# A change to a kernel

A Trainium2 kernel in raw Bass. Each change is traced through the code before it is run; then its result is given, and at the end why.

## The inputs

From the reference program:

~~~python
D_MODEL = 1024
BATCH = 1
SEQ = 512
DEPTH = 2
CHUNK = 64
N_MIXERS = 2
N_A = (DEPTH + 1) // 2
N_B = DEPTH // 2
D_RNN = D_MODEL
RG_BLOCKS = 4
RG_BW = D_RNN // RG_BLOCKS
CONV_W = 4
RG_C = 8.0
SB_HEADS = 16
SB_HEAD_DIM = D_MODEL // SB_HEADS
Q_BLOCK = 128
D_FF = int(math.ceil(8 * D_MODEL / 3 / 256) * 256)
RMS_EPS = 1e-6
DEPTH_2 = 1
GRID_W = 64
HEAD_DIM = 64
NA_HEADS = 8
NA_KH_MAX = 8
NA_KW = 16
NA_QBLK = 16
NA_BAND = 2 * NA_KW
NA_W = NA_HEADS * HEAD_DIM
GQA_HEADS = 8
GQA_KV_HEADS = 2
GQA_QBLK = 128
ROPE_THETA = 10000.0
GQA_Q_W = GQA_HEADS * HEAD_DIM
GQA_KV_W = GQA_KV_HEADS * HEAD_DIM
MEM_TOKENS = 256
MEM_HEADS = 4
MEM_HEAD_DIM = 128
MEM_W = MEM_HEADS * MEM_HEAD_DIM
N_BRANCH = 3
BRANCH_WIDTH = 512
GATE_W = N_BRANCH * D_MODEL
IN_W = 3 * NA_W + GQA_Q_W + 2 * GQA_KV_W + MEM_W + GATE_W
N_EXPERTS = 16
EC_CAPACITY_FACTOR = 2
D_FF_EXPERT = 1024
LN_EPS = 1e-5
DN_ALPHA = (2 * DEPTH_2) ** 0.25
DN_BETA = (8 * DEPTH_2) ** -0.25
NEG_INF = -1e30
def setup_inputs(seed=0):
    out = dict(first_inputs(seed))
    for name, value in second_inputs(seed + 1).items():
        if name != "x":
            out[name + "_2"] = value
    return out
def setup_inputs(seed=0):
    import zlib
    import numpy as np
    out = dict(_drawn_inputs(seed))
    spreads = {}
    factors = {'norm_mix_g': 2.92,
     'a_b_r': 8.0,
     'a_b_i': 8.0,
     'b_gate_2': 8.0,
     'na_rpb_2': 29.273,
     'gqa_q_gain_2': 8.0,
     'gqa_k_gain_2': 8.0,
     'ln2_b_2': 2.75}
    for name, (base, spread) in spreads.items():
        noise = np.random.default_rng([zlib.crc32(name.encode()), seed]).standard_normal(out[name].shape)
        drawn = base * np.exp(spread * noise) if base else spread * noise
        out[name] = __import__('jax').numpy.asarray(drawn.astype(out[name].dtype))
    for name, factor in factors.items():
        out[name] = (out[name] * factor).astype(out[name].dtype)
    return out
~~~

## The kernel

This version passes the check below. Parts that the changes do not touch are left out, as marked.

~~~python
import math
from collections import namedtuple
from contextlib import ExitStack
import numpy as np
import concourse.bass as bass
from concourse import mybir
F = mybir.dt.float32
R = mybir.dt.float32r
B16 = mybir.dt.bfloat16
ALU = mybir.AluOpType
ACT = mybir.ActivationFunctionType
AX = mybir.AxisListType
T = 512
D = 1024
DC = 8
# ... lines 16 to 18 left out
RMS_EPS = 1e-6
LN_EPS = 1e-5
NRAW = 6
NSPL = 3
AHEAD = 2
NE = 16
# ... lines 25 to 30 stand in the diff
_at = 0
for _n, _w in (("gmix", 16), ("gffn", 16), ("gfin", 8), ("cw", 32), ("cb", 8), ("br", 8), ("bi", 8),
               ("lam", 8), ("bg", 24), ("qg", 1), ("kg", 1), ("l1g", 8), ("l1b", 8), ("l2g", 8),
               ("l2b", 8), ("eps", 2)):
    VEC[_n] = _at
    _at += _w
NVEC = _at
CST = {}
_at = 0
for _n, _w in (("ident", 128), ("ones", 128), ("bones", 128), ("anti", 128), ("tri", 128), ("nmask", 128),
               ("swap", 128), ("cos", 512), ("sin", 512), ("mask", 768), ("iota", 64)):
    CST[_n] = _at
# ... lines 43 to 45 left out
OFF = (0, 512, 1024, 896)
WID = (512, 384, 256, 128)
# ... lines 48 to 51 left out
    def did(self, *event):
        self.n += self.step
        self.at[event] = self.n
        return self.sem, self.step
# ... lines 56 to 61 left out
class Order:
    def __init__(self):
        self.steps, self.units, self.groups = [], [], {}
        self.bank, self.before = {}, {}
        self.free, self.freed = list(range(8)), {}
    def add(self, *step):
        self.steps.append(step)
    def claim(self, *key):
        b = self.free.pop(0)
        self.bank[key], self.before[key] = b, self.freed.get(b)
    def release(self, key, signal, *event):
        b = self.bank[key]
        assert b not in self.free
        self.freed[b] = (signal, event)
        self.free.append(b)
# ... lines 77 to 81 left out
    def group(self, key, units, rhs, fresh=False, n=T, k0=0):
# ... lines 83 to 94 left out
    def lin(self, key, units, rhs, fresh=False, n=T, k0=0):
        self.group(key, units, rhs, fresh, n, k0)
        self.tiles(key, 0, self.groups[key].total)
    def lin_steps(self, key, units, rhs, done, fresh=False, n=T, size=4):
# ... lines 99 to 105 left out
    def last(self, key):
        return "g", *key
# ... lines 108 to 144 left out
        key = ("out", 0, c, "last") if last else ("out", 0, c)
# ... lines 146 to 250 left out
def add_x(o, key, c, mul=1.0):
# ... lines 252 to 328 left out
        o.freed[b] = ("soft", ("t", DC - 1, b // 3))
    o.only(0, 1, 2, 3, 4, 5, 6, 7)
    for c in range(DC):
        key = ("out", 1, c)
# ... lines 333 to 357 left out
        o.bank[key], o.before[key] = b, obank[b]
# ... lines 359 to 572 left out
        o.freed[b] = obank[b]
# ... lines 574 to 578 left out
    for tb in range(4):
# ... lines 580 to 589 left out
def experts_order(o, us):
# ... lines 591 to 617 left out
    o.claim("warm")
# ... lines 619 to 623 left out
    o.release(("lg",), "route", "lg")
    o.claim("aft")
    o.add("turn_af")
    o.add("warm", 58)
    o.release(("warm",), "ex", "warm")
    o.add("topk")
    o.release(("aft",), "route", "out", 0)
    o.claim("pot")
    o.add("places")
    o.release(("pot",), "route", "po")
    def gather(q, d):
        o.claim("ga", q, d)
        o.add("gather", q, d)
        o.release(("ga", q, d), "xs", q, d)
    def scatter(i, *tbs):
        for tb in tbs:
            for h in range(2):
# ... lines 641 to 646 stand in the diff
        o.add("carry", tb)
    for i in range(8):
        q = i // 2
        for n in range(4):
            o.claim("h", i, n)
        if i == 0:
# ... lines 653 to 655 left out
        for k in range(8):
            if i % 2 and i < 7:
                gather(q + 1, k)
            o.add("up", i, k)
            if i == 0 and k + 2 < 8:
                gather(0, k + 2)
            if i == 7 and 1 <= k < 5:
                scatter(6, k - 1)
# ... lines 664 to 675 stand in the diff
            o.claim("gw", q)
            o.add("slot_gates", q)
            o.release(("gw", q), "xs", "gw", q)
            for j in range(2):
                o.claim("gt", "e", q, j)
# ... lines 681 to 684 left out
        for half in range(2):
            o.claim("ht", i, half)
            o.add("h_turn", i, half)
            o.release(("ht", i, half), "turn", "ht", i, half)
        for n in range(2):
            o.claim("y", i, n)
# ... lines 691 to 697 left out
    for tb in range(4):
# ... lines 699 to 717 left out
    for tb in range(4):
# ... lines 719 to 732 left out
def program(nc, I, OUT, plan, stop=None):
    o = whole_order()
    S = {}
    with ExitStack() as ctx:
        def sb(name, shape, dt=F, cx=None):
            return (cx or ctx).enter_context(nc.sbuf_tensor(name, shape, dt))
        def signal(name, step=1):
            S[name] = Signal(ctx.enter_context(nc.semaphore("s_" + name)), plan[name] if plan is not None else None, step)
            return S[name]
        PS = ctx.enter_context(nc.psum_tensor("PS", [128, 8, 512], F))
        X = sb("X", [128, DC, T])
        V = sb("V", [128, NVEC])
        C = sb("C", [128, NCST])
        LC = sb("LC", [128, 16])
# ... lines 747 to 749 left out
        SM = sb("SM", [128, 16])
# ... lines 751 to 794 left out
        ZP = [sb(f"ZP{i}", [128, 1280], F, ph) for i in range(2)]
# ... lines 796 to 839 left out
        XL = sb("XL", [128, 4, D], R, px)
        early = [sb(f"SL{i}", [128, 2048], F, px) for i in range(3)]
        XH = sb("XH", [128, 4, D], R, px)
# ... lines 843 to 850 left out
        pa = ExitStack()
        once = [sb("SL15", [128, 2048], F, pa)]
        pa.close()
        HG = sb("HG", [128, D], F, px)
        HT = sb("HT", [128, DC, 128], F, px)
        late = [sb(f"SL{i}", [128, 2048], F, px) for i in (10, 11)]
# ... lines 857 to 870 stand in the diff
        GA = sb("GA", [128, 8], F, px)
        T8 = sb("T8", [16, 8], F, px)
        IR = sb("IR", [128, 128], R, px)
        px.close()
        d_vec, d_cst, d_out = signal("d_vec", 16), signal("d_cst", 16), signal("d_out", 16)
        d_x = [signal(f"d_x{i}", 16) for i in range(DC)]
# ... lines 877 to 890 stand in the diff
            return C[:, CST[n] + a:CST[n] + a + w]
        ident, ones, bones, anti = cst("ident"), cst("ones"), cst("bones"), cst("anti")
        MF = AT[:, :, :].rearrange("p a (b n) -> p (a b) n", n=256)
        MMH = YP[1][:, 0, :, :].rearrange("p a (b n) -> p (a b) n", n=256)
        MML = YP[1][:, 1, :, :].rearrange("p a (b n) -> p (a b) n", n=256)
        NQ = [AT[:, 2 - 2 * i:4 - 2 * i, :] for i in range(2)]
# ... lines 897 to 901 left out
        def rows(tb, h):
            return X[:, 4 * h:4 * h + 4, 128 * tb:128 * tb + 128]
        def bank(*key):
            return PS[:, o.bank[key], :]
# ... lines 906 to 909 left out
        def window(cb, t):
            return t.rearrange("p (r w) -> p r w", r=8)[:, :, BAND[cb]:BAND[cb] + 32]
        def heads_bank(h):
            return PS[:, 3 * h:3 * h + 3, :].rearrange("p a b -> p (a b)")
        def freed(*key):
# ... lines 915 to 924 stand in the diff
                    loads.append((I["wgu"][2 * i + e2, 128 * k:128 * k + 128, :], False))
            for k in range(4):
                for e2 in range(2):
                    loads.append((I["wdn"][2 * i + e2, 256 * k:256 * k + 256, :].rearrange("(a p) n -> p a n", p=128), True))
        def sp_program(e):
            e.dma_start(V[:, :], I["vec"]).then_inc(*d_vec.did())
            for u, (name, idx, nt) in enumerate(units):
# ... lines 932 to 938 left out
                elif name == "wout" and isinstance(idx[0], slice):
                    src = src.rearrange("c p a n -> p c a n")
                dst = RAW[u % NRAW][:, 0:nt * 128]
                dst = (dst.rearrange("p (c a b) -> p c a b", c=4, a=2) if name == "wout" and isinstance(idx[0], slice)
                       else dst.rearrange("p (a b) -> p a b", a=nt))
                e.dma_start(dst, src).then_inc(*d_raw[u % NRAW].did(u))
            for i, (src, two) in enumerate(loads):
                j = slot(i)
                if i == 0:
                    e.wait_ge(*lin(*o.last(("br", 0, DC - 1))))
                elif i == 7:
# ... lines 950 to 958 stand in the diff
                e.wait_ge(*(lnx("out", c) if c % 2 == 0 else ln("out", c)))
                e.dma_start(OUT[c], X[:, c, :]).then_inc(*d_out.did(c))
            e.wait_ge(*d_out(DC - 1))
        def pool_program(e):
            e.memset(WM[:, :].bitcast(F), 1.0).then_inc(*pool.did("warm"))
# ... lines 964 to 966 left out
            for kind, *a in o.steps:
# ... lines 968 to 981 left out
                elif kind == "m2_consts":
                    e.wait_ge(*xup("d", 1, 1, DC - 1))
# ... lines 984 to 997 left out
                elif kind == "na_mask":
                    c, cb = a
                    f = BAND[cb] - 16 * cb + 16
                    if c:
                        e.wait_ge(*tr("nt", c - 1, cb))
# ... lines 1003 to 1012 left out
                elif kind == "x_turn":
                    tb, = a
                    e.wait_ge(*tr("xt", tb, 1))
                    e.wait_ge(*hi("xh", tb))
                    e.tensor_tensor(XL[:, tb, :], XF[:, tb, :], XH[:, tb, :].bitcast(F), ALU.subtract).then_inc(
                        *xnl.did(tb))
                elif kind == "branch" and a[0] == 1:
                    _, d = a
                    e.wait_ge(*gated("br", 1, d))
                    e.tensor_tensor(ACC[:, d, :], ACC[:, d, :], GX[:, d % 2, :], ALU.add).then_inc(*acc.did(1, d))
        def pool_norm(e, n, c):
            e.wait_ge(*sq(n, c))
            if c == 0:
                e.tensor_copy(SA[:, :], SQ[:, 0, :]).then_inc(*sa.did(n, 0))
            else:
                e.wait_ge(*sa(n, c - 1))
                e.tensor_tensor(SA[:, :], SA[:, :], SQ[:, c % 2, :], ALU.add).then_inc(*sa.did(n, c))
        def x_ready(e, n, c):
            if n == 0:
                e.wait_ge(*d_x[c]())
            else:
                e.wait_ge(*xup(*((None, ("out", 0, c) if c > 3 else ("out", 0, c, "last"), ("d", 0, 1, c), ("out", 1, c) if c % 2 else ("out", 1, c, "last"),
                                  ("d", 1, 1, c))[n])))
        def act_split(e, u):
            n = units[u][2] * 128
            e.wait_ge(*d_raw[u % NRAW](u))
            if u >= NSPL:
                e.wait_ge(*lin("u", u - NSPL))
            e.activation(WH[u % NSPL][:, 0:n], RAW[u % NRAW][:, 0:n], ACT.Copy).then_inc(*whs.did("u", u))
# ... lines 1042 to 1047 left out
        def act_turn(e, key, dst, n):
            e.wait_ge(*tr(*key))
            e.activation(dst, bank(*key)[:, 0:128 * n].rearrange("p (j q) -> p j q", j=n), ACT.Copy).then_inc(
                *turn.did(*key))
        def act_program(e):
            for c in range(DC):
                e.dma_start(X[:, c, :], I["x"][:, c, :]).then_inc(*d_x[c].did())
            for kind, *a in o.steps:
# ... lines 1056 to 1081 left out
                elif kind == "taps":
# ... lines 1083 to 1087 left out
                    e.activation(XC[s][:, :], XB[p][:, 4:T + 4], ACT.Identity, bias=vec("cb", c),
                                 scale=vec("cw", 24 + c)).then_inc(*gate.did("tap", c))
# ... lines 1090 to 1103 left out
                elif kind == "sigmoid":
# ... lines 1105 to 1108 left out
                    e.activation(RI[p][:, w, :], bank("ri", n, p, w), ACT.Sigmoid,
                                 bias=vec(("br", "bi")[w], 2 * n + p)).then_inc(*gate.did("ri", n, p, w))
# ... lines 1111 to 1160 left out
                elif kind == "turn_w":
                    c, p = a
                    e.wait_ge(*tr("w", c, p))
                    e.activation(WT[p][:, :], heads_bank(p)[:, 0:1280], ACT.Copy).then_inc(*soft.did("t", c, p))
                elif kind == "heads":
                    c, = a
                    e.wait_ge(*att("val", c))
                    e.activation(OH[:, c, :], bank("val", c), ACT.Copy).then_inc(*hi.did("o", c))
                elif kind == "mem_halves":
                    e.wait_ge(*d_mem())
                    for c in range(DC):
                        e.activation(MMH[:, c, :], MF[:, c, :], ACT.Copy).then_inc(*hi.did("mem", c))
                elif kind == "gate2":
# ... lines 1174 to 1176 left out
                    e.activation(G, G, ACT.Tanh, bias=HB[:, 8 * g + d:8 * g + d + 1], scale=0.5).then_inc(*gate.did("g", g, d))
# ... lines 1178 to 1186 left out
                elif kind == "mem_values":
                    h, = a
                    e.wait_ge(*att("mo", h))
                    e.activation(YP[0][:, 0, h, :], bank("mo", h), ACT.Copy).then_inc(*hi.did("b", 8 + h))
# ... lines 1191 to 1194 left out
                elif kind == "rope_b":
                    name, = a
                    e.wait_ge(*red("rope", name))
                    e.activation(ST[:, :], bank("rope_n", name), ACT.Sqrt, bias=vec("eps", 0), scale=1.0 / 64).then_inc(
                        *root.did("rope", name))
                elif kind == "gqa_score":
# ... lines 1201 to 1203 left out
                    for y in range(2):
                        if 4 * c + u >= 2:
                            e.wait_ge(*tr("gt2", *divmod(4 * c + u - 2, 4), y))
                        e.activation(PG[2 * k + y][:, :], bank("gs", c, u, y), ACT.Exp, bias=SM[:, 8 * k + 2 + y:8 * k + 3 + y],
                                     scale=0.125, accum_out=SM[:, 8 * k + 4 + y:8 * k + 5 + y]).then_inc(
# ... lines 1209 to 1215 left out
                elif kind == "gqa_values":
                    c, u = a
                    if u == 3:
                        e.wait_ge(*att("go", c, 3))
                        e.activation(YP[1][:, 0, c, :], bank("go", c), ACT.Copy).then_inc(*hi.did("b", 4 + c))
# ... lines 1221 to 1234 left out
                elif kind == "na_values":
                    c, u = a
                    if u == 3:
                        e.wait_ge(*att("no", c, 3))
                        e.activation(by_row(YP[0][:, 0, c, :]), by_column(bank("no", c)), ACT.Copy).then_inc(*hi.did("b", c))
                elif kind == "merged":
                    d, = a
                    e.wait_ge(*gated("acc", d))
                    e.activation(GH[:, d, :], ACC[:, d, :], ACT.Copy, scale=0.5).then_inc(*hi.did("g", d))
                elif kind == "stat":
                    n, tb = a
                    e.wait_ge(*ln("var", n, tb))
                    e.activation(SD[:, 0, tb:tb + 1], MV[:, tb, 1:2], ACT.Sqrt, bias=vec("eps", 1)).then_inc(
                        *lnx.did("sd", n, tb))
                elif kind == "norm":
                    n, tb = a
                    e.wait_ge(*ln("shift", n, tb))
                    e.activation(XF[:, tb, 0:512], bank(("mix", "fin")[n], tb, 0), ACT.Identity,
                                 bias=SD[:, 2, tb:tb + 1], scale=SD[:, 1, tb:tb + 1]).then_inc(*lnx.did("x", n, tb))
                    if n and tb < 3:
                        e.activation(XF[:, tb, 512:1024], bank("fin", tb, 1), ACT.Identity, bias=SD[:, 2, tb:tb + 1],
                                     scale=SD[:, 1, tb:tb + 1]).then_inc(*lnx.did("x", 1, tb, 1))
                elif kind == "x_turn":
                    tb, = a
                    e.wait_ge(*tr("xt", tb, 0))
                    e.activation(rows(tb, 0), bank("xt", tb, 0).rearrange("p (c t) -> p c t", c=4), ACT.Copy).then_inc(
# ... lines 1261 to 1264 left out
                    e.activation(XH[:, tb, :], XF[:, tb, :], ACT.Copy).then_inc(*hi.did("xh", tb))
                elif kind == "affinity":
                    e.wait_ge(*route("sub"))
                    e.activation(AF[:, :], AF[:, :], ACT.Exp).then_inc(*prob.did("route"))
                elif kind == "silu":
                    i, n = a
# ... lines 1271 to 1276 stand in the diff
                    if q:
                        e.wait_ge(*ex("sc", 2 * (q - 1) + j, 3, 1))
                    e.wait_ge(*tr("gt", "e", q, j))
                    e.activation(GT[j][:, :], bank("gt", "e", q, j), ACT.Copy).then_inc(*turn.did("gt", q, j))
                elif kind == "h_turn":
                    i, half = a
                    act_turn(e, ("ht", i, half), HT[:, 4 * half:4 * half + 4, :], 4)
                elif kind == "y_out":
                    i, n = a
                    e.wait_ge(*ex("y", i))
                    e.wait_ge(*xs("gw", i // 2))
                    if i:
# ... lines 1289 to 1298 stand in the diff
                                     ACT.Copy).then_inc(*hi.did("sum", tb, h))
                elif kind == "out" and a[0] % 2 == 0:
                    c, = a
                    e.wait_ge(*tr("ot", c))
                    e.activation(X[:, c, :], bank("ot", c), ACT.Identity, bias=vec("l2b", c), scale=vec("l2g", c)).then_inc(
                        *lnx.did("out", c))
# ... lines 1305 to 1309 left out
        def dve_low(e, dst, src, high, *event):
            e.wait_ge(*hi(*event))
            e.tensor_tensor(dst, src, high.bitcast(F), ALU.subtract).then_inc(*lo.did(*event))
        def dve_scaled(e, dst, src, done, event, m=1.0, r=None):
            r = RS[:, 0:T] if r is None else r
            e.wait_ge(*lin(*done))
# ... lines 1316 to 1320 left out
        def dve_softmax_max(e, key, Sc, k, scale):
            m, nm = SM[:, 4 * k:4 * k + 1], SM[:, 4 * k + 1:4 * k + 2]
            if Sc is not None:
                e.wait_ge(*att(*key))
                e.tensor_reduce(m, Sc, AX.X, ALU.max).then_inc(*masked.did(*key))
            e.wait_ge(*masked(*key))
            e.tensor_scalar(nm, m, -scale, None, ALU.mult).then_inc(*smax.did("m", *key))
# ... lines 1328 to 1333 left out
        def dve_program(e):
            for kind, *a in o.steps:
# ... lines 1336 to 1339 left out
                elif kind == "low":
                    n, c = a
                    name, i = NORMS[n]
                    e.wait_ge(*hi("h", n, c))
# ... lines 1344 to 1376 left out
                elif kind == "lam" and a[0] == 1:
                    lam = V[:, VEC["lam"]:VEC["lam"] + 8]
                    e.tensor_scalar(LC[:, 0:8], lam, 0.0, 8.0, ALU.min, ALU.mult).then_inc(*conv.did("lam", 0))
# ... lines 1380 to 1384 left out
                    e.tensor_scalar(LC[:, 8:16], LC[:, 0:8], -1.0, None, ALU.mult).then_inc(*conv.did("lam"))
                elif kind == "gelu_in":
                    n, p = a
                    dve_scaled(e, GG[p][:, :], bank("gt", 2 * n + p), o.last(("gt", 2 * n + p)), ("gt", 2 * n + p))
# ... lines 1389 to 1404 left out
                        e.wait_ge(*conv("h", n, p))
                        e.wait_ge(*gate("gelu", n, p))
                        e.tensor_tensor(t, t, GG[p][:, :], ALU.mult).then_inc(*conv.did("y", n, p))
                elif kind == "scan_out":
                    n, = a
                    for p in range(2):
# ... lines 1411 to 1419 stand in the diff
                        e.scalar_tensor_tensor(out=X[:, c, :], in0=bank(*key), scalar=m, in1=X[:, c, :], op0=ALU.mult,
                                               op1=ALU.add).then_inc(*xup.did(*key))
                elif kind == "swiglu":
                    l, half, f = a
                    z, i = f % 2, half * FH + f
                    dve_scaled(e, G1[l][:, z, :], bank("g", l, i), o.last(("g", l, i)), ("g", l, i))
                    dve_scaled(e, U1[l][:, z, :], bank("u", l, i), o.last(("u", l, i)), ("u", l, i))
# ... lines 1427 to 1430 left out
                elif kind == "sb_consts":
                    e.tensor_copy(IB[:, 0:128], ident).then_inc(*stick.did("ident"))
                    e.tensor_copy(IB[:, 128:256], cst("nmask")).then_inc(*stick.did("consts"))
                elif kind == "qkv":
                    c, i = a
                    dve_scaled(e, QK[c % 2][:, i, :], bank("qkv", c, i), o.last(("qkv", c, i)), ("qkv", c, i),
                               0.125 if i == 0 else 1.0)
                elif kind == "vn":
                    c, = a
                    e.wait_ge(*tr("vn", c))
                    e.tensor_copy(VN[c % 2][:, :], bank("vn", c)).then_inc(*turned.did("vn", c))
                elif kind == "stick":
                    c, p = a
                    e.wait_ge(*soft("p", c, p))
                    for i in range(4):
                        back = ZP[p][:, OFF[3 - i]:OFF[3 - i] + WID[3 - i]][:, ::-1]
# ... lines 1447 to 1456 left out
                elif kind == "m2_consts":
# ... lines 1458 to 1468 left out
                    e.tensor_scalar(LC[:, 0:8], V[:, VEC["gfin"]:VEC["gfin"] + 8], ALPHA, None, ALU.mult).then_inc(
                        *gated.did("gfin"))
                elif kind == "final_x":
# ... lines 1472 to 1474 left out
                    e.scalar_tensor_tensor(out=X[:, c, :], in0=X[:, c, :], scalar=LC[:, c:c + 1], in1=RS[:, :],
                                           op0=ALU.mult, op1=ALU.mult).then_inc(*xup.did("final", c))
# ... lines 1477 to 1484 left out
                elif kind == "mk":
                    h, = a
                    e.wait_ge(*lin(*o.last(("mk", h))))
                    e.tensor_copy(MKV[:, h, 0, :], bank("mk", h)[:, 0:256]).then_inc(*scaled.did("mk", h))
                elif kind == "mv":
                    h, = a
                    e.wait_ge(*lin(*o.last(("mv", h))))
                    if h >= 2:
                        e.wait_ge(*tr("mvn", h - 2))
                    e.tensor_copy(VT[:, h % 2, :], bank("mv", h)[:, 0:256]).then_inc(*scaled.did("mv", h))
                elif kind == "natural":
                    key, = a
                    e.wait_ge(*tr(*key))
# ... lines 1498 to 1504 left out
                elif kind == "gate2":
                    g, d = a
                    G = ACC[:, d, :] if g == 2 else GX[:, d % 2, :]
                    if g == 1 and d >= 2:
                        e.wait_ge(*acc(1, d - 2))
                    elif g == 0 and d < 2:
                        e.wait_ge(*acc(1, d + 6))
                    dve_scaled(e, G, bank("gate", g, d), o.last(("gate", g, d)), ("gate", g, d))
                elif kind == "branch":
# ... lines 1514 to 1516 left out
                    e.wait_ge(*lin(*o.last(("br", g, d))))
                    e.scalar_tensor_tensor(out=G, in0=G, scalar=1.0, in1=bank("br", g, d), op0=ALU.add,
                                           op1=ALU.mult).then_inc(*gated.did("br", g, d))
                    if g == 0:
                        e.wait_ge(*gated("br", g, d))
                        e.wait_ge(*acc(1, d))
                        e.tensor_tensor(ACC[:, d, :], ACC[:, d, :], G, ALU.add).then_inc(*gated.did("acc", d))
# ... lines 1524 to 1622 left out
                elif kind == "stat":
                    n, tb = a
                    if n == 0:
                        e.wait_ge(*lin("mix", tb))
                    for h in range(2):
                        if n:
                            e.wait_ge(*ex("sc", 7, tb, h))
# ... lines 1630 to 1644 left out
                elif kind == "x_turn":
                    tb, = a
                    e.wait_ge(*tr("xt", tb, 1))
                    e.tensor_copy(rows(tb, 1), bank("xt", tb, 1).rearrange("p (c t) -> p c t", c=4)).then_inc(
                        *route.did("xt", tb))
                elif kind == "affinity":
                    lg = AF[:, :].rearrange("p (a e) -> p a e", a=4)
                    m4, bc = SM[:, 0:4], SM[:, 0:4].unsqueeze(2).to_broadcast([128, 4, 16])
                    e.wait_ge(*ex("lg", 3))
                    e.tensor_tensor(lg, bank("lg")[:, 0:64].rearrange("p (a e) -> p a e", a=4),
                                    LB[:, :].unsqueeze(1).to_broadcast([128, 4, 16]), ALU.add).then_inc(*route.did("lg"))
                    e.wait_ge(*route("lg"))
                    e.tensor_reduce(m4, lg, AX.X, ALU.max).then_inc(*route.did("max"))
                    e.wait_ge(*route("max"))
                    e.tensor_tensor(lg, lg, bc, ALU.subtract).then_inc(*route.did("sub"))
                    e.wait_ge(*prob("route"))
                    e.tensor_reduce(m4, lg, AX.X, ALU.add).then_inc(*route.did("sum"))
                    e.wait_ge(*route("sum"))
                    e.reciprocal(m4, m4).then_inc(*route.did("div"))
                    e.wait_ge(*route("div"))
                    e.tensor_tensor(lg, lg, bc, ALU.mult).then_inc(*route.did("af"))
                elif kind == "topk":
                    e.wait_ge(*tr("aft"))
# ... lines 1668 to 1682 left out
                elif kind == "places":
                    e.wait_ge(*tr("pot"))
                    e.tensor_copy(PO[:, :], bank("pot")[:, 0:64]).then_inc(*route.did("po"))
                    e.wait_ge(*route("po"))
                elif kind == "one_hot":
                    q, = a
                    if q:
                        e.wait_ge(*tr("gt", "e", q - 1, 1))
                    io = cst("iota", 0, 64).unsqueeze(1).unsqueeze(1).to_broadcast([128, 4, 4, CAP])
                    po = PO[:, :].rearrange("p (t e) -> p t e", t=4)[:, :, 4 * q:4 * q + 4].unsqueeze(3)
                    e.tensor_tensor(PE[:, :, :].rearrange("p t (e c) -> p t e c", e=4), io,
                                    po.to_broadcast([128, 4, 4, CAP]), ALU.is_equal).then_inc(*xs.did("hot", q))
                elif kind == "gather":
                    q, d = a
                    e.wait_ge(*ex("ga", q, d))
                    if q:
                        e.wait_ge(*ex("w", 12 * (2 * q - 1) + d))
                    e.tensor_scalar(XS[:, d, :], bank("ga", q, d)[:, 0:256], vec("l1g", d), vec("l1b", d), ALU.mult,
                                    ALU.add).then_inc(*xs.did(q, d))
                elif kind == "silu":
                    i, n = a
                    hg = HG[:, 512 * n:512 * n + 512]
                    e.wait_ge(*silu(i, n))
                    e.tensor_tensor(hg, hg, bank("h", i, 2 + n), ALU.mult).then_inc(*mul.did(i, n))
                elif kind == "slot_gates":
# ... lines 1708 to 1723 stand in the diff
                    e.wait_ge(*ex("sc", i, tb, h))
                    if i == 0:
                        e.tensor_copy(y, new).then_inc(*xup.did("sc", i, tb, h))
                    else:
                        e.tensor_tensor(y, y, new, ALU.add).then_inc(*xup.did("sc", i, tb, h))
                elif kind == "y_out":
                    i, n = a
                    e.wait_ge(*hi("y2", i, n))
                    e.scalar_tensor_tensor(out=YOL[:, 512 * n:512 * n + 512], in0=bank("y", i, n), scalar=GA[:, i:i + 1],
                                           in1=YOH[:, 512 * n:512 * n + 512].bitcast(F), op0=ALU.mult,
                                           op1=ALU.subtract).then_inc(*lo.did("y2", i, n))
                elif kind == "halves":
                    tb, = a
                    for h in range(2):
                        half = slice(512 * h, 512 * h + 512)
                        dve_low(e, XL[:, tb, half].rearrange("p (c t) -> p c t", c=4), rows(tb, h),
                                XH[:, tb, half].rearrange("p (c t) -> p c t", c=4), "sum", tb, h)
                elif kind == "out" and a[0] % 2:
                    c, = a
                    e.wait_ge(*tr("ot", c))
                    e.tensor_scalar(X[:, c, :], bank("ot", c), vec("l2g", c), vec("l2b", c), ALU.mult, ALU.add).then_inc(
                        *ln.did("out", c))
        def pe_tiles(e, key, k0, k1):
            g, k = o.groups[key], 0
            out = bank(*key)[:, 0:g.n]
            for u, first, nt, ends in g.units:
                wh, wl = WH[u % NSPL], WL[u % NSPL]
                for t in range(nt):
                    if k0 <= k < k1:
# ... lines 1753 to 1761 left out
                        if t == nt - 1 and ends:
                            m.then_inc(*lin.did("u", u))
                            if k == g.total - 1:
                                lin.also("g", *key)
                        elif k == g.total - 1:
                            m.then_inc(*lin.did("g", *key))
# ... lines 1768 to 1797 left out
        def pe_turn(e, key, parts):
            for j, src in enumerate(parts):
                m = e.transpose(bank(*key)[:, 128 * j:128 * j + 128], src, ident)
                if j == len(parts) - 1:
                    m.then_inc(*tr.did(*key))
        def pe_program(e):
            for kind, *a in o.steps:
# ... lines 1805 to 1811 left out
                elif kind == "rest":
# ... lines 1813 to 1819 left out
                    e.wait_ge(*(sa(n, 7) if n else summed(7)))
# ... lines 1821 to 1857 left out
                elif kind == "scores":
                    c, before = a
# ... lines 1860 to 2012 left out
                elif kind == "mix":
# ... lines 2014 to 2018 left out
                    for tb in tbs:
                        xh, xl = (G[:, k, 128 * tb:128 * tb + 128] for G in (GH, GL))
                        for h in range(2):
                            out, cols = bank("mix", tb, h), slice(512 * h, 512 * h + 512)
# ... lines 2023 to 2035 left out
                elif kind == "logits":
                    tb, = a
                    if tb == 0:
                        e.wait_ge(*freed("lg"))
# ... lines 2040 to 2045 left out
                    m.then_inc(*ex.did("lg", tb))
                elif kind == "warm":
                    n, = a
                    e.wait_ge(*freed("warm"))
                    e.wait_ge(*hi("xh", 0))
                    for i in range(n):
                        m = e.matmul(bank("warm"), XH[:, 0, 0:128], XH[:, 0, 0:512], start=True, stop=True)
                    m.then_inc(*ex.did("warm"))
                elif kind == "turn_af":
# ... lines 2055 to 2058 left out
                    m.then_inc(*tr.did("aft"))
                elif kind == "places":
# ... lines 2061 to 2064 left out
                    m.then_inc(*tr.did("pot"))
                elif kind == "gather":
                    q, d = a
                    e.wait_ge(*freed("ga", q, d))
                    if d == 0:
                        e.wait_ge(*xs("hot", q))
                    for tb in range(4):
                        if q + d == 0:
                            e.wait_ge(*xnl(tb))
                        cols = slice(128 * d, 128 * d + 128)
                        e.matmul(bank("ga", q, d)[:, 0:256], XH[:, tb, cols], PE[:, tb, :], start=tb == 0, stop=False)
                        m = e.matmul(bank("ga", q, d)[:, 0:256], XL[:, tb, cols], PE[:, tb, :], start=False, stop=tb == 3)
                    m.then_inc(*ex.did("ga", q, d))
                elif kind == "up":
# ... lines 2079 to 2082 left out
                    if i % 2 == 0:
                        e.wait_ge(*xs(i // 2, k))
                    l0 = 24 * i + 2 * k
                    e.wait_ge(*d_slot[slot(l0)](l0))
                    e.wait_ge(*d_slot[slot(l0 + 1)](l0 + 1))
# ... lines 2088 to 2092 left out
                    m.then_inc(*ex.did("w", 12 * i + k))
                    if k == 7:
                        ex.also("h", i)
                elif kind == "slot_gates":
# ... lines 2097 to 2104 left out
                    m.then_inc(*ex.did("gw", q))
# ... lines 2106 to 2109 left out
                elif kind == "h_turn":
                    i, half = a
                    e.wait_ge(*freed("ht", i, half))
                    e.wait_ge(*mul(i, half))
                    pe_turn(e, ("ht", i, half), [HG[:, 512 * half + 128 * j:512 * half + 128 * j + 128] for j in range(4)])
                elif kind == "down":
                    i, k = a
                    if k == 0:
                        e.wait_ge(*turn("ht", i, 1))
# ... lines 2119 to 2121 left out
                    e.wait_ge(*d_slot[slot(l0)](l0))
                    e.wait_ge(*d_slot[slot(l0 + 1)](l0 + 1))
                    for f in range(2):
                        for n in range(2):
                            for e2 in range(2):
                                m = e.matmul(bank("y", i, n)[64 * e2:64 * e2 + 64, :], HT[:, 2 * k + f, 64 * e2:64 * e2 + 64],
                                             SL[slot(l0 + e2)][:, 1024 * f + 512 * n:1024 * f + 512 * n + 512],
                                             start=k + f == 0, stop=k == 3 and f == 1)
                    m.then_inc(*ex.did("w", 12 * i + 8 + k))
                    if k == 3:
                        ex.also("y", i)
                elif kind == "scatter":
                    i, tb, h = a
                    if tb == 0:
                        e.wait_ge(*lo("y2", i, h))
                        e.wait_ge(*turn("gt", i // 2, i % 2))
                    if i < 7:
                        out = bank("sc", i, tb, h)
# ... lines 2140 to 2154 stand in the diff
                        out, cols = bank("fin", tb, h), slice(512 * h, 512 * h + 512)
                        e.wait_ge(*freed("fin", tb, h))
                        e.wait_ge(*lo("sum", tb, h))
                        e.matmul(out, IR[:, :], XH[:, tb, cols], start=True, stop=False, skip_group_check=True)
                        e.matmul(out, IR[:, :], XL[:, tb, cols], start=False, stop=False, skip_group_check=True)
                elif kind == "out_turn":
# ... lines 2161 to 2165 left out
                    m = e.transpose(bank("ot", c)[:, 128 * tb:128 * tb + 128], XF[:, tb, 128 * c:128 * c + 128], ident)
                    if tb == 3:
                        m.then_inc(*tr.did("ot", c))
# ... lines 2169 to 2175 left out
def _consts():
    c = np.zeros((128, NCST), np.float32)
    i = np.arange(128)
    def put(n, a):
        c[:, CST[n]:CST[n] + a.shape[1]] = a
# ... lines 2181 to 2204 left out
    put("iota", np.tile(np.arange(1, 65, dtype=np.float32), (128, 1)))
# ... lines 2206 to 2209 left out
def _layout(a):
# ... lines 2211 to 2232 left out
    rows = lambda m: np.ascontiguousarray(m.T.reshape(-1, 128, m.shape[0]).transpose(1, 0, 2))
# ... lines 2234 to 2282 left out
~~~

## The check

Each version is built for the chip and then run in the instruction-level simulator with its race detector on. The run must end, and the outputs must be finite and agree with the reference within bounds. A version can fail by a data race, a semaphore race, a deadlock, NaN or inf, wrong values, a read of memory that it has not written, or a refusal by the build. The simulator fills memory that was never written with NaN and refuses most reads of bytes that still belong to an earlier tile. The race detector takes semaphore waits and drains, with what follows from them, as order. Queue order serves between TensorE's matmuls and transposes, except in the row-tile case below; on another engine it does not order a compute instruction's write after an earlier compute instruction's read, whatever the distance. It also counts as data races, when nothing orders them, two engines on one PSUM bank and 32-partition quadrant, reads included; two matmuls from different row tiles of one tiling mode into one bank and quadrant; and two Pool instructions in which different Q7 cores both read or both write the same 16 partitions, the cores being counted from each operand's start partition. A wait on an engine's compute instruction covers its earlier compute instructions. Most reads of SBUF or PSUM bytes last written under another tensor's name are refused, padding included.

## Change 1, to the kernel above

~~~diff
--- before.py
+++ after.py
@@ -25,6 +25,8 @@
 CAP = 64
 NEARLY = 10
 NRING = 15
+ONCE = (10, 11, 17, 18)
+NBACK = 4
 NGATE = 4
 NWARM = 21
 VEC = {}
@@ -641,6 +643,17 @@
                 o.claim("sc", i, tb, h)
                 o.add("scatter", i, tb, h)
                 o.release(("sc", i, tb, h), "xup", "sc", i, tb, h)
+    def back(c):
+        if c == 0:
+            o.add("ident")
+        if c:
+            o.claim("xb", c - 1)
+            o.add("back_turn", c - 1)
+            o.release(("xb", c - 1), "xup", "back", c - 1)
+        if c < DC:
+            o.claim("xr", c)
+            o.add("back", c)
+            o.release(("xr", c), "back", c)
     def carry(tb):
         for h in range(2):
             o.claim("fin", tb, h)
@@ -664,12 +677,16 @@
                 o.add("halves", k - 1)
             elif i == 7 and k >= 5 and k < 7:
                 carry(k - 5)
+            elif i == NBACK:
+                back(k)
+        if i == NBACK:
+            back(DC)
         for n in range(2):
             o.add("silu", i, n)
             o.release(("h", i, n), "silu", i, n)
             o.release(("h", i, 2 + n), "mul", i, n)
         if i == 0:
-            o.add("alpha_x")
+            o.add("alpha")
         elif i < 7:
             scatter(i - 1, *range(4))
         if i % 2 == 0:
@@ -857,14 +874,15 @@
         early += [sb(f"SL{i}", [128, 2048], F, px) for i in range(3, 9)]
         early += [C[:, CST["bones"]:CST["bones"] + 2048]]
         late += [sb(f"SL{i}", [128, 2048], F, px) for i in (12, 13, 14)]
+        x_slots = [X[:, 4 * i:4 * i + 4, :].rearrange("p c t -> p (c t)") for i in range(2)]
         pa = ExitStack()
         once += [sb("SL16", [128, 2048], F, pa)]
         pa.close()
         YOH = sb("YOH", [128, D], R, px)
         YOL = sb("YOL", [128, D], R, px)
         GT[1] = sb("GT1", [128, T], R, px)
-        SL = early + late + once
-        assert CST["bones"] + 2048 <= CST["iota"] and len(early) == NEARLY and len(SL) == NRING + 2
+        SL = early + late + once + x_slots
+        assert CST["bones"] + 2048 <= CST["iota"] and len(early) == NEARLY and len(SL) == NRING + len(ONCE)
         BN = sb("BN", [128, 4, 2, 6], F, px)
         MV = sb("MV", [128, 4, 2], F, px)
         SD = sb("SD", [128, 3, 4], F, px)
@@ -877,14 +895,14 @@
         d_raw = [signal(f"d_raw{i}", 16) for i in range(NRAW)]
         d_mem = signal("d_mem", 16)
         d_bias = [signal(f"d_bias{i}", 16) for i in range(2)]
-        d_slot = [signal(f"d_slot{i}", 16) for i in range(NRING + 2)]
+        d_slot = [signal(f"d_slot{i}", 16) for i in range(NRING + len(ONCE))]
         lin, red, att, tr, ex = (signal(n) for n in ("lin", "red", "att", "tr", "ex"))
         whs, hi, sq, root, gate, soft, prob, turn, silu, yout, xnat, lnx = (signal(n) for n in (
             "whs", "hi", "sq", "root", "gate", "soft", "prob", "turn", "silu", "yout", "xnat", "lnx"))
         wlo, summed, lo, rsv, scaled, conv, xup, turned, stick, smax, masked, gated, roped, route, xs, mul, ln = (
             signal(n) for n in ("wlo", "summed", "lo", "rsv", "scaled", "conv", "xup", "turned", "stick", "smax",
                                 "masked", "gated", "roped", "route", "xs", "mul", "ln"))
-        sa, pool, acc, xnl = (signal(n) for n in ("sa", "pool", "acc", "xnl"))
+        sa, pool, acc, xnl, back = (signal(n) for n in ("sa", "pool", "acc", "xnl", "back"))
         def vec(n, i=0):
             return V[:, VEC[n] + i:VEC[n] + i + 1]
         def cst(n, a=0, w=128):
@@ -915,10 +933,10 @@
             name, event = o.before[key]
             return S[name](*event)
         def slot(i):
-            if i in (NEARLY, NEARLY + 1):
-                return NRING + i - NEARLY
-            return (i if i < NEARLY else i - 2) % NRING
-        loads = []
+            if i in ONCE:
+                return NRING + ONCE.index(i)
+            return (i - sum(j < i for j in ONCE)) % NRING
+        loads, last_in = [], {}
         for i in range(8):
             for k in range(8):
                 for e2 in range(2):
@@ -950,9 +968,11 @@
                     e.wait_ge(*lo("g", DC - 1))
                 elif i == NEARLY:
                     e.wait_ge(*lin("mix", 3))
-                if i >= NRING + 2:
-                    before = i - NRING - 2 if i < NEARLY + NRING + 2 else i - NRING
-                    e.wait_ge(*ex("w", before // 2))
+                elif i == ONCE[2]:
+                    e.wait_ge(*ex("lg", 3))
+                if j in last_in:
+                    e.wait_ge(*ex("w", last_in[j] // 2))
+                last_in[j] = i
                 dst = SL[j][:, :].rearrange("p (a n) -> p a n", a=2) if two else SL[j][:, :]
                 e.dma_start(dst, src).then_inc(*d_slot[j].did(i))
             for c in range(DC):
@@ -1271,6 +1291,8 @@
                     e.wait_ge(*ex("h", i))
                     if i:
                         e.wait_ge(*tr("ht", i - 1, n))
+                    if i == NBACK:
+                        e.wait_ge(*tr("xb", DC - 2 + n))
                     e.activation(HG[:, 512 * n:512 * n + 512], bank("h", i, n), ACT.Silu).then_inc(*silu.did(i, n))
                 elif kind == "scatter_t":
                     q, j = a
@@ -1289,10 +1311,18 @@
                         e.wait_ge(*ex("sc", i - 1, 3, 1))
                     e.activation(YOH[:, 512 * n:512 * n + 512], bank("y", i, n), ACT.Copy, scale=GA[:, i:i + 1]).then_inc(
                         *hi.did("y2", i, n))
+                elif kind == "ident":
+                    e.activation(IR[:, :], ident, ACT.Copy).then_inc(*hi.did("ident"))
+                elif kind == "back":
+                    c, = a
+                    e.wait_ge(*ex("xr", c))
+                    e.wait_ge(*(tr("xb", c - 2) if c >= 2 else tr("ht", NBACK - 1, 1)))
+                    if c == 0:
+                        e.wait_ge(*xs("alpha"))
+                    e.activation(HG[:, 512 * (c % 2):512 * (c % 2) + 512], bank("xr", c), ACT.Identity,
+                                 bias=LC[:, 8 + c:9 + c], scale=LC[:, c:c + 1]).then_inc(*back.did(c))
                 elif kind == "halves":
                     tb, = a
-                    if tb == 0:
-                        e.activation(IR[:, :], ident, ACT.Copy).then_inc(*hi.did("ident"))
                     for h in range(2):
                         e.wait_ge(*xup("sc", 6, tb, h))
                         e.activation(XH[:, tb, 512 * h:512 * h + 512].rearrange("p (c t) -> p c t", c=4), rows(tb, h),
@@ -1411,9 +1441,7 @@
                         dve_low(e, YL[:, 2 * n + p, :], TA[p][:, 1, :], YH[:, 2 * n + p, :], "y", 2 * n + p)
                 elif kind == "add_x":
                     key, c, m = a
-                    e.wait_ge(*(ex(*key) if key[0] == "sc" else lin(*o.last(key))))
-                    if key == ("sc", 0, c):
-                        e.wait_ge(*xs("alpha", c))
+                    e.wait_ge(*lin(*o.last(key)))
                     if m == 1.0:
                         e.tensor_tensor(X[:, c, :], X[:, c, :], bank(*key), ALU.add).then_inc(*xup.did(*key))
                     else:
@@ -1708,16 +1736,15 @@
                     q, = a
                     e.wait_ge(*ex("gw", q))
                     e.tensor_copy(GA[:, 2 * q:2 * q + 2], bank("gw", q)[:, 0:2]).then_inc(*xs.did("gw", q))
-                elif kind == "alpha_x":
-                    e.wait_ge(*ex("lg", 3))
+                elif kind == "alpha":
                     e.tensor_scalar(LC[:, 0:8], V[:, VEC["l1g"]:VEC["l1g"] + 8], ALPHA, None, ALU.mult).then_inc(
                         *xs.did("alpha", "g"))
                     e.tensor_scalar(LC[:, 8:16], V[:, VEC["l1b"]:VEC["l1b"] + 8], ALPHA, None, ALU.mult).then_inc(
-                        *xs.did("alpha", "b"))
-                    e.wait_ge(*xs("alpha", "b"))
-                    for c in range(DC):
-                        e.tensor_scalar(X[:, c, :], X[:, c, :], LC[:, c:c + 1], LC[:, 8 + c:9 + c], ALU.mult,
-                                        ALU.add).then_inc(*xs.did("alpha", c))
+                        *xs.did("alpha"))
+                elif kind == "back_turn":
+                    c, = a
+                    e.wait_ge(*tr("xb", c))
+                    e.tensor_tensor(X[:, c, :], X[:, c, :], bank("xb", c), ALU.add).then_inc(*xup.did("back", c))
                 elif kind == "scatter" and a[0] < 7:
                     i, tb, h = a
                     y, new = rows(tb, h), bank("sc", i, tb, h).rearrange("p (c t) -> p c t", c=4)
@@ -2140,15 +2167,25 @@
                         e.wait_ge(*freed("sc", i, tb, h))
                     else:
                         out = bank("fin", tb, h)
-                    if i == 0:
-                        for c in range(4):
-                            e.wait_ge(*xs("alpha", 4 * h + c))
-                            e.matmul(out[:, 128 * c:128 * c + 128], rows(tb, h)[:, c, :], ident, start=c == 0, stop=False,
-                                     is_transpose=True, skip_group_check=True)
                     hot, cols = GT[i % 2][:, 128 * tb:128 * tb + 128], slice(512 * h, 512 * h + 512)
-                    e.matmul(out, hot, YOH[:, cols], start=0 < i < 7, stop=False, skip_group_check=True)
+                    e.matmul(out, hot, YOH[:, cols], start=i < 7, stop=False, skip_group_check=True)
                     e.matmul(out, hot, YOL[:, cols], start=False, stop=True, skip_group_check=True).then_inc(
                         *ex.did("sc", i, tb, h))
+                elif kind == "back":
+                    c, = a
+                    e.wait_ge(*freed("xr", c))
+                    if c == 0:
+                        e.wait_ge(*hi("ident"))
+                    for tb in range(4):
+                        out, cols = bank("xr", c)[:, 128 * tb:128 * tb + 128], slice(128 * c, 128 * c + 128)
+                        e.matmul(out, XH[:, tb, cols], IR[:, :], start=True, stop=False, skip_group_check=True)
+                        m = e.matmul(out, XL[:, tb, cols], IR[:, :], start=False, stop=True, skip_group_check=True)
+                    m.then_inc(*ex.did("xr", c))
+                elif kind == "back_turn":
+                    c, = a
+                    e.wait_ge(*freed("xb", c))
+                    e.wait_ge(*back(c))
+                    pe_turn(e, ("xb", c), [HG[:, 512 * (c % 2) + 128 * tb:512 * (c % 2) + 128 * tb + 128] for tb in range(4)])
                 elif kind == "carry":
                     tb, = a
                     for h in range(2):
~~~

### Trace

1. The diff, in its order.
- `ONCE = (10, 11, 17, 18)` and `NBACK = 4` are new constants.
- `back(c)` adds steps "ident", "back_turn", "back" and claims banks "xb" and "xr".
- The up loop for i == 4 calls `back(k)`, then `back(DC)`; "alpha_x" becomes "alpha".
- `x_slots` makes two load slots of X, and SL grows to 19.
- `d_slot` grows to 19 and a signal "back" is added.
- `slot(i)` and the reuse wait (`last_in`) are rewritten; load 17 gains a wait on `ex("lg", 3)`.
- ACT: silu at i == 4 gains a wait, "ident" moves out of "halves", and "back" writes HG.
- DVE: `add_x` loses its "sc" case, "alpha" writes LC only, and "back_turn" adds into X.
- PE: scatter 0 starts from zero; "back" and "back_turn" are added.

2. Slots. For i < 10, slot = i, 0..9. Loads 10 and 11 take 15 and 16. Load 12 gives 10, so 12..16 give 10..14. Loads 17 and 18 take 17 and 18, the X halves. Load 19 gives (19-4)%15 = 0, load 20 gives 1, load 33 gives 14, load 34 gives 0. SL is early (10), late (2+3 = 5), once (2), x_slots (2): 19, which meets the assert. The order matches: SL15 and SL16 are indices 15 and 16.

3. Reuse. At load 19, j = 0 and `last_in[0]` = 0, so the wait is `ex("w", 0)`. Load 34 waits for load 19's user, `ex("w", 9)`. The event numbering holds: up does 12*i + k with loads 24i+2k and +1, so load l has user l//2. Down k = 0 uses loads 24i+16 and 17, user 12i+8. Loads 17 and 18 belong to users 8 and 9 of i = 0. `last_in` is filled inside sp_program; if that function runs twice (plan None, then planned), the dict must be fresh. `loads, last_in = [], {}` sits in `program`, at the level of `loads`, so each program call renews it.

4. Does the X slot load overwrite X while X is still read? Load 17 waits `ex("lg", 3)`, the last logits matmul on PE. The logits read X, or XF/XH turned. X rows are written by x_turn on ACT (`rows(tb, 0)`) and DVE (`rows(tb, 1)`). The "xt" transposes read XF, and the logits presumably read the turned rows after waiting on both. The old "alpha_x" step took the same `ex("lg", 3)` as enough order for DVE to overwrite X after ACT's writes and PE's reads. The logits' lines are left out, but that old write into every X row covers the same hazard. Which half would ever be skipped? Logits contract over all of D, so both halves of every tb are read.

5. The first read of X slots is by down k = 0 at i = 0 (load 17), and by k = 1 (load 18). Load 16 is at slot 14. Down k = 0 uses loads 16 and 17, k = 1 uses 18 and 19. Load 19 waits `ex("w", 0)`, load 20 `ex("w", 0)`, both before. The loads queue in SP order, so load 17 waiting on lg 3 also holds load 18 and later; logits precede the expert loop in PE order and need no load past 17. Load 19 comes well after. No cycle.

6. Is `SL[17]` legal under its dtype? It is a view of X in F; SL tiles are F as well, and are used as the moving operand `SL[slot(l0 + e2)][:, 1024 * f + ...]`. HT is F too, so the matmul is fp32 on both sides. `X[:, 4*i:4*i+4, :].rearrange("p c t -> p (c t)")` gives [128, 2048], contiguous. `SL[j][:, :].rearrange("p (a n) -> p a n", a=2)` on an AP is the use already made of `C[:, ...]` in early. Tensor names: a DMA writes X under X's own name, so the read carries the same name.

7. After the down matmuls of i = 0, who overwrites X? DVE "scatter" for i == 0: `e.tensor_copy(y, new)` into rows(tb, h). It waits `ex("sc", 0, tb, h)`. The sc matmuls follow on PE all of down for i = 0 (they need y and `lo("y2", 0, h)`), and `ex` is incremented in PE order, so the wait covers `ex("w", 9)`. The copy overwrites all of X over the eight (tb, h) pairs: rows(tb, h) is chunks 4h..4h+3, tokens 128tb..+127. Closed by that wait.

8. Values of scatter 0. With `start=i < 7`, i = 0 opens with True, i = 7 accumulates onto the carry with False. Previously i = 0 held the transposed alpha·X in bank orientation, that is rows = tokens, and the copy stored X in token-major. So X from scatter 0 on is token-major: partition = token, block tb, chunk c of 128 channels at `X[:, 4h+c, 128tb..]`. back_turn must therefore add, for channel chunk c, token-major data: `X[:, c, :]` is partition token, column 128tb + channel. 

9. Back, k = c. `matmul(out[:, tb], XH[:, tb, cols], IR)` computes XH[tb, cols].T @ I: channels on partitions, tokens in columns, bank [128, 512]. XH and XL hold XF's split, normalised x with tokens on partitions. ACT then applies per-channel scale l1g·ALPHA and bias l1b·ALPHA, with LC[:, c] and LC[:, 8+c]. Transposing HG block tb gives tokens on partitions and channels in columns at 128tb; `X[:, c, :] += bank`. That matches step 8. Four matmul pairs in one bank each start=True at disjoint columns; the clear drops bits of finished blocks only, data kept. The Trainium skill's PSUM page says first_mm clears bits, not data, so completed blocks stand.

10. XH and XL at i = 4: XH is overwritten by "halves" at i = 7 only, and XL first there. The gather at odd i reads them. Does halves wait for back's reads? ACT's halves waits `xup("sc", 6, tb, h)`, fed by PE's sc 6, later on PE than back. DVE's XL write waits `hi("sum", ...)`, after that. Closed.

11. IR: "ident" now is added at `back(0)`, i = 4. ACT reads `ident` from C at CST["ident"], offset 0, below bones, so not in a load slot. PE waits `hi("ident")`. At i = 7, the carry reads IR, with `lo("sum")`; the write is long ordered. IR is allocated in px and earlier had a first write here as well, dtype R from activation. The old occupant of those bytes predates the expert phase; the same tile got written at i = 7 before. Could earlier accesses be unordered at i = 4? GA and T8 neighbours are already in use at i = 0. ACT at i = 4 has passed waits on much of PE and DVE.

12. LC: DVE "alpha" writes LC without the old `ex("lg", 3)`. Who last read LC? `final_x` reads LC[:, 0:8] ("gfin") on DVE, and ACT's earlier lam use and others read LC in the first model. DVE reached "affinity" before, which waits `ex("lg", 3)` itself, and "alpha" follows at i = 0 in the order. So the wait is still held by program order on DVE's stream. LC[:, 0:8]'s earlier DVE reads in final_x have led through xup to later PE work, which lg follows. V is not rewritten. ACT "back" waits `xs("alpha")`, the second increment on DVE; the skill's rule makes a wait on an engine's instruction cover earlier ones here, as the check states.

13. HG. ACT "back" c = 0 writes HG[0:512], waiting `tr("ht", 3, 1)`: PE's h_turn of i = 3 both halves done, having waited `mul(3, half)`, so DVE's HG writes are done too. For c = 1 the same, half 1. c = 2 waits `tr("xb", 0)`. In order, back(2) adds back_turn 1 before back 2, fine. Silu i = 4, n = 0 waits `tr("xb", 6)`, n = 1 `tr("xb", 7)`: half 0 last held c = 6, half 1 c = 7. Silu is added after back(DC), so PE has back_turn 7 ahead of h_turn 4.

14. Is X's scatter order sound? back_turn at i = 4 comes on DVE after scatter(2) (in i = 3) and before scatter(3), in the same DVE queue. Read-modify-write of X[:, c, :] after `xup("sc", 2, tb, h)`: queue order alone is not order on DVE, so is there a wait? It waits `tr("xb", c)`. PE's back_turn waits freed("xb", c) and `back(c)`.  PE's up steps hold four "h" banks for i = 4. The eight scatters of i = 2 rotate through all eight banks b0..b7; then ht takes b0, b1, y takes b2, b3, and h(4, 0..3) takes b4..b7, last freed by xup up to ("sc", 2, 3, 1). The lines where up waits on freed are left out, but a wait there would cover scatter 2.

15. Now the other side: does scatter(3) wait for the back adds? With four h banks held, four are free, f0..f3. The claims run xr0 f0, xb0 f1, xr1 f2, xb1 f3, xr2 f0, and on: xr6 f0, xb6 f1, xr7 f2, xb7 f3. Then silu and mul append the h banks. So sc(3,0,0) takes f0, freed by `back(6)`; sc(3,0,1) takes f1, freed by `xup("back", 6)`; sc(3,1,0) takes f2, freed by `back(7)`; sc(3,1,1) takes f3, freed by `xup("back", 7)`.

16. DVE scatter (3,0,0) touches chunks 0..3. PE's back_turn 7 waited for f3's earlier user, xb5, so `xup("back", 5)` is covered. Sound. DVE scatter (3,0,1) runs `e.tensor_tensor(y, y, new, ALU.add)` on rows(0, 1), chunks 4..7, tokens block 0, after only `ex("sc", 3, 0, 1)`. That carries `xup("back", 6)`. Chunk 7, columns 0..127, was written by back_turn 7. Does another wait carry it?
- ACT's silu(4, n) waits `tr("xb", 6 + n)`, which is PE reading HG, before the DVE add.
- DVE's mul steps wait `silu(4, n)`; nobody waits on mul(4, n) before h_turn, which is added after scatter(3).
- PE's tb == 0 waits are `lo("y2", 3, h)` and `turn("gt", 1, 1)`, both older than back_turn 7.
None closes it. The Vector page says program order does not make a same-engine read-after-write safe without a semaphore; intervening mul steps are distance, which the detector does not take as order.

17. PSUM and operands otherwise: back_turn reads one PSUM input plus X; IR, XH, XL are R on both sides; HG and ident are F as in h_turn. No deadlock: ACT back c needs tr xb c-2, issued earlier on PE.

18. Weighing: the forecast is a data race on X[:, 7, 0:128] between DVE's back_turn 7 and DVE's scatter (3, 0, 1). It depends on the four-bank rotation, whose y releases are partly unprinted. Values would likely be right otherwise.

Verdict before the run: it fails with a data race (chance of passing: 23 in 100).

### Result

The version failed with a data race.

~~~text
RaceCondition: Single-core race (core 0)
READ(X) without proper synchronization with prior op WRITE(X) which is DVE instruction #1398, but this READ is only synchronized with DVE instructions through #1397.
Prior Instruction I-6381 : DVE TensorTensor wait:S[s_tr]>=131 out=[dt.float32@X_set+3584:[[4096, 128], [1, 512]]] in=[dt.float32@X_set+3584:[[4096, 128], [1, 512]], dt.float32@PS_set+3072:[[4096, 128], [1, 512]]] op=AluOpType.add  update:S[s_xup]++1
Current Instruction I-6389 : DVE TensorTensor wait:S[s_ex]>=123 out=[dt.float32@X_set+2048:[[4096, 128], [512, 4], [1, 128]]] in=[dt.float32@X_set+2048:[[4096, 128], [512, 4], [1, 128]], dt.float32@PS_set+1536:[[4096, 128], [1, 512]]] op=AluOpType.add  update:S[s_xup]++1
~~~

## Trying a fix

Step 16 found this fault: the prior write at X_set+3584 is back_turn 7 on chunk 7 (#1398), and the read at X_set+2048 is scatter (3, 0, 1), ordered only through #1397. A wait on `xup("back", DC - 1)` before scatter 3 closes it for all eight adds.

~~~diff
--- before.py
+++ after.py
@@ -1749,4 +1749,6 @@
                     i, tb, h = a
                     y, new = rows(tb, h), bank("sc", i, tb, h).rearrange("p (c t) -> p c t", c=4)
+                    if i == NBACK - 1 and tb + h == 0:
+                        e.wait_ge(*xup("back", DC - 1))
                     e.wait_ge(*ex("sc", i, tb, h))
                     if i == 0:
~~~

`back(DC)` is added before `scatter(i - 1, ...)` at i == NBACK, so back_turn 7 stands earlier on DVE and the wait cannot deadlock. Taken once at (3, 0, 0), it orders every later DVE read and write of X. Later scatters meet the same bank rotation as before the change. No memory or semaphore is added. What remains is a fault after this point, in the left-out lines or in the values, that the race hid. Chance of passing: 87 in 100.

The patched version passed the check.

The run confirms that the one added wait removes the reported race and that no second fault stood behind it in the simulator; the patched version was not run on a chip. The patch cures the fault and keeps the whole change. It orders slightly more than the race needs: scatter (3, 0, 0) touches chunks 0 to 3 and now also waits for the add into chunk 7. The same wait at scatter (3, 0, 1) would serve.

## Why change 1 failed

The deciding rule is the check's: queue order on DVE does not order a read or write after an earlier write, so a wait or an explicit drain has to cover the add. Before the change scatters 2 and 3 followed each other as the only DVE updates of X, and by step 14's rotation the `h` banks of i = 4 had been freed by scatter 2's `xup` events. PE's waits for those banks, whose lines in `up` are left out, stand before its scatter 3, so `ex` carried that order to DVE. The new adds came in between, without a wait for the last one.

On a chip harm is unlikely: the Trainium skill's VectorE page reports stale same-engine reads, but says one intervening DVE op removes them. By the printed order two `mul` steps and scatter (3, 0, 0) stand between. That is a measurement, not a guarantee.

The trace in hindsight. The forecast was right, and steps 15 and 16 decided it. One line of step 16 is false, without changing the outcome: it says that nobody waits on `mul(4, n)` before h_turn. The printed `o.release(("h", i, 2 + n), "mul", i, n)` puts those banks back before scatter 3. By step 15's rotation scatters (3, 2, 1) and (3, 3, 1) take them, so PE's `freed` wait there is on `mul(4, 0)` and `mul(4, 1)`. Both come after scatter (3, 0, 1), so they do not order it.

Step 4 rested on left-out logits lines, step 14 on left-out waits in `up`, and step 18 named partly unprinted y releases. Step 11 ended on an argument about earlier waits rather than on a closing line. The patched version differs from the failing one only by the added wait and passed, so in the simulator the X load slots, IR, LC, HG and the values hold. The trace named no second fault.

To carry over. When a new step and a later step on the same engine, other than TensorE, touch the same bytes and at least one of them writes, check for a completion wait or a drain that reaches the new step's last instruction on those bytes; PSUM bank reuse may carry the order only as far as an earlier one.
